# A change to a kernel

A Trainium2 kernel in Tile for eight cores. Each change is traced through the code before it is run; then its result is given, and at the end why.

## The inputs

From the reference program:

~~~python
D_MODEL = 2048
BATCH = 1
SEQ = 256
DEPTH = 1
PLE_DIM = 256
CONV_WIDTH = D_MODEL // 2
CONV_K = 3
HG_DK = 128
HG_DV = 128
HG_HEADS = (D_MODEL // 2) // HG_DV
CHUNK = 32
D_FF = ((8 * D_MODEL // 3 + 127) // 128) * 128
LN_EPS = 1e-5
RMS_EPS = 1e-6
ALPHA = (2.0 * DEPTH) ** 0.25
BETA = (8.0 * DEPTH) ** -0.25
MIX_SIZES = (CONV_WIDTH,) * 3 + (HG_HEADS * HG_DK,) * 2 + (HG_HEADS * HG_DV,) * 2 + (D_MODEL,) * 2
MIX_COLS = sum(MIX_SIZES)
kernel_name = "hybrid_conv_hgrn2_macaron_deepnorm"
_drawn_inputs = setup_float32
def setup_float32(seed: int = 0) -> dict:
    key = jax.random.key(0)
    ks = jax.random.split(key, 18)
    nrm = lambda k, shape, scale: jax.random.normal(k, shape, jnp.float32) * scale
    L = DEPTH
    return {
        "x": nrm(ks[0], (BATCH, SEQ, D_MODEL), 1.0),
        "p": nrm(ks[1], (L, BATCH, SEQ, PLE_DIM), 1.0),
        "ln_g": 1.0 + nrm(ks[2], (L, 4, D_MODEL), 0.02),
        "ln_b": nrm(ks[3], (L, 4, D_MODEL), 0.02),
        "ffn1_w_in": nrm(ks[4], (L, D_MODEL, 2 * D_FF), D_MODEL ** -0.5),
        "ffn1_w_out": nrm(ks[5], (L, D_FF, D_MODEL), BETA * D_FF ** -0.5),
        "mix_w_in": nrm(ks[6], (L, D_MODEL, MIX_COLS), D_MODEL ** -0.5),
        "conv_w": nrm(ks[7], (L, CONV_K, CONV_WIDTH), CONV_K ** -0.5),
        "hg_lower_bound": nrm(ks[8], (L + 1, HG_HEADS * HG_DK), 0.1),
        "hg_norm_w": 1.0 + nrm(ks[9], (L, HG_DV), 0.02),
        "branch_w_conv": nrm(ks[10], (L, CONV_WIDTH, D_MODEL), BETA * CONV_WIDTH ** -0.5),
        "branch_w_hgrn": nrm(ks[11], (L, HG_HEADS * HG_DV, D_MODEL), BETA * (HG_HEADS * HG_DV) ** -0.5),
        "mix_w_out": nrm(ks[12], (L, D_MODEL, D_MODEL), BETA * D_MODEL ** -0.5),
        "ffn2_w_in": nrm(ks[13], (L, D_MODEL, 2 * D_FF), D_MODEL ** -0.5),
        "ffn2_w_out": nrm(ks[14], (L, D_FF, D_MODEL), BETA * D_FF ** -0.5),
        "ple_w_gate": nrm(ks[15], (L, D_MODEL, D_MODEL), D_MODEL ** -0.5),
        "ple_w_proj": nrm(ks[16], (L, PLE_DIM, D_MODEL), BETA * PLE_DIM ** -0.5),
    }
def setup_float32(seed=0):
    import zlib
    import numpy as np
    out = dict(_drawn_inputs(seed))
    spreads = {}
    factors = {'hg_lower_bound': 8.0, 'hg_norm_w': 8.0}
    for name, (base, spread) in spreads.items():
        noise = np.random.default_rng([zlib.crc32(name.encode()), seed]).standard_normal(out[name].shape)
        drawn = base * np.exp(spread * noise) if base else spread * noise
        out[name] = __import__('jax').numpy.asarray(drawn.astype(out[name].dtype))
    for name, factor in factors.items():
        out[name] = (out[name] * factor).astype(out[name].dtype)
    return out
def setup_inputs():
    return {k: jnp.asarray(v).astype(jnp.bfloat16) for k, v in setup_float32(0).items()}
~~~

## The kernel

This version passes the check below.

~~~python
import numpy as np
import ml_dtypes
from concourse import mybir
import concourse.bass as bass
from concourse.kernels.custom_comms import mesh
S8 = ("core_a", "core_b", "hbm")
RG = [list(range(8))]
BF = mybir.dt.bfloat16
I32 = mybir.dt.int32
F32 = mybir.dt.float32
ACT = mybir.ActivationFunctionType
ALU = mybir.AluOpType
AX = mybir.AxisListType.X
ET = mybir.EngineType
ALPHA = 2.0 ** 0.25
LN_EPS = 1e-5
RMS_EPS = 1e-6
FF = 688
KT = [128, 128, 128, 128, 128, 48]
def input_shard_spec():
    return {
        "ffn1_w_out": (None, S8, None),
        "ffn2_w_out": (None, S8, None),
        "conv_w": (None, None, S8),
        "hg_lower_bound": (None, S8),
        "branch_w_conv": (None, None, S8),
        "branch_w_hgrn": (None, None, S8),
        "mix_w_out": (None, S8, None),
        "ple_w_gate": (None, None, S8),
        "ple_w_proj": (None, None, S8),
    }
def _levels():
    s = np.arange(128)[:, None]
    t = np.arange(128)[None, :]
    out = np.full((128, 128), -1.0, np.float32)
    for l in range(7):
        m = 64 >> l
        out[(s // (2 * m) == t // (2 * m)) & ((s // m) % 2 == 0) & ((t // m) % 2 == 1)] = l
    out[s == t] = 7
    return out
def kernel(tc, ins, outs):
    nc = tc.nc
    PE, V, A, G, SP = nc.tensor, nc.vector, nc.scalar, nc.gpsimd, nc.sync
    pid = nc.sync.partition_id()
    pidv = nc.vector.partition_id()
    sync_dep = mybir.DependencyInfo(mybir.DependencyClass.Sync, mybir.DependencyReason.DATA)
    levels_np = _levels().astype(ml_dtypes.bfloat16)
    ident_np = np.eye(128, dtype=np.float32).astype(ml_dtypes.bfloat16)
    levels_d = nc.inline_tensor(levels_np, name="gla_levels")
    ident_d = nc.inline_tensor(ident_np, name="ident_tbl")
    with tc.sbuf_pool(name="wts", bufs=1) as wp, tc.sbuf_pool(name="acts", bufs=1) as ap, \
            tc.sbuf_pool(name="work", bufs=2) as wk, tc.sbuf_pool(name="work1", bufs=1) as w1, \
            tc.psum_pool(name="ps", bufs=1) as pp, \
            tc.manual_schedule(engines={ET.PE, ET.DVE, ET.Activation, ET.Pool, ET.SP}):
        def bank(n, dt=F32):
            return pp.tile([128, 512 if dt == F32 else 1024], dt, name=f"bank{n}", tag=f"bank{n}")
        issued = []
        window = [1600000]
        def wload(out, in_, nbytes):
            i = SP.dma_start(out=out, in_=in_)
            acc = 0
            for prev, n in reversed(issued):
                acc += n
                if acc + nbytes > window[0]:
                    tc.add_manual_dep(i.ins, prev.ins.name, sync_dep, reason="load window")
                    break
            issued.append((i, nbytes))
        x_d = ins["x"][0]
        xraw = [ap.tile([128, 2048], BF, name=f"xraw{h}", tag=f"xraw{h}") for h in range(2)]
        for c in range(2):
            wload(xraw[0][:, c * 1024:(c + 1) * 1024], x_d[0:128, c * 1024:(c + 1) * 1024], 128 * 2048)
        ident = ap.tile([128, 128], BF, name="ident")
        A.dma_start(out=ident[:], in_=ident_d[:, :])
        onesr = ap.tile([128, 128], BF, name="onesr")
        V.memset(onesr[:], 1.0 / 128.0)
        wins = [wp.tile([128, 1408], BF, name=f"win{k}") for k in range(16)]
        for t in wins:
            V.memset(t[:, 1392:1408], 0.0)
        wtail = wp.tile([128, 2048], BF, name="wtail")
        V.memset(wtail[:], 0.0)
        hTs = [ap.tile([128, 6, 128], BF, name=f"hT{h}") for h in range(2)]
        for t in hTs:
            V.memset(t[64:128, 5, :], 0.0)
        masks = ap.tile([128, 8, 128], BF, name="masks")
        lev = wk.tile([128, 128], BF, name="lev", tag="SX")
        A.dma_start(out=lev[:], in_=levels_d[:, :])
        for l in range(8):
            G.tensor_scalar(masks[:, l, :], lev[:], float(l), None, op0=ALU.is_equal)
        raws = [ap.tile([64, 128], BF, name=f"raw_{key}") for key in ("ln_g", "ln_b")]
        craw = ap.tile([6, 128], BF, name="craw")
        praw = ap.tile([128, 2, 256], BF, name="praw")
        def load_small():
            for key, raw in zip(("ln_g", "ln_b"), raws):
                wload(raw[:], ins[key][0].rearrange("l (j p) -> (l j) p", p=128), 20000)
            wload(craw[0:3, :], ins["conv_w"][0], 10000)
            wload(craw[3:5, :], ins["hg_lower_bound"][:, :], 10000)
            wload(craw[5:6, :], ins["hg_norm_w"][:, :], 10000)
        def load_small2():
            wload(praw[:], ins["p"][0, 0].rearrange("(h t) c -> t h c", h=2), 128 * 1024)
        def load_ffn(n, otags):
            w_in = ins[f"ffn{n}_w_in"][0]
            w_out = ins[f"ffn{n}_w_out"][0]
            wout = []
            for k in range(16):
                t = wins[k]
                if n == 2:
                    window[0] = 730000
                if n == 1 and k == 2:
                    wload(xraw[1][:], x_d[128:256, :], 128 * 4096)
                wload(t[:, 0:704], w_in[k * 128:(k + 1) * 128, bass.ds(pid * FF, 704)], 128 * 1408)
                wload(t[:, 704:1392], w_in[k * 128:(k + 1) * 128, 5504:11008][:, bass.ds(pid * FF, FF)], 128 * 1376)
            if n == 2:
                window[0] = 800000
            for k in range(6):
                t = wtail if k == 5 else wp.tile([128, 2048], BF, name=f"wout{n}_{k}", tag=otags[k])
                if n == 1 and k == 2:
                    load_small()
                for c in range(1 if k == 5 else 2):
                    w = 2048 if k == 5 else 1024
                    wload(t[:KT[k], c * w:(c + 1) * w], w_out[k * 128:k * 128 + KT[k], c * w:(c + 1) * w], KT[k] * w * 2)
                wout.append(t)
            return wins, wout
        def load_mix():
            w = ins["mix_w_in"][0]
            res = {}
            secs = w[:, 0:7168].rearrange("p (s n) -> p s n", s=7)
            for nm, lo, hi in (("hg", 3, 7), ("cv", 0, 3), ("gt", 0, 2)):
                ts = []
                for k in range(16):
                    if k % 4 == 0:
                        c = 128 * (hi - lo) if nm != "gt" else 512
                        t = wp.tile([128, 4, c], BF, name=f"mix_{nm}{k // 4}", tag=f"mix_{nm}{k // 4}")
                    if nm == "gt":
                        if k % 4 == 0:
                            for a in range(2):
                                src = w[k * 128:(k + 4) * 128, 7168 + 2048 * a:9216 + 2048 * a][:, bass.ds(pid * 256, 256)]
                                wload(t[:, :, a * 256:(a + 1) * 256], src.rearrange("(k p) b -> p k b", p=128), 256 * 1024)
                    else:
                        src = secs[k * 128:(k + 1) * 128, lo:hi, bass.ds(pid * 128, 128)]
                        wload(t[:, k % 4, :].rearrange("p (a b) -> p a b", a=hi - lo), src, 128 * c * 4)
                    ts.append(t[:, k % 4, :])
                res[nm] = ts
            return res
        def load_rows(key, nk, cols, tag):
            per = 2048 // cols
            ts = []
            for i in range((nk + per - 1) // per):
                n = min(per, nk)
                t = wp.tile([128, n, cols], BF, name=f"w_{key}{i}", tag=tag[i])
                if n > 1:
                    for c in range(0, n, n // 2):
                        r0 = (i * per + c) * 128
                        wload(t[:, c:c + n // 2], ins[key][0, r0:r0 + n * 64, :].rearrange("(k p) n -> p k n", p=128), n * 64 * cols * 2)
                else:
                    for c in range(0, cols, cols // 2):
                        wload(t[:, 0, c:c + cols // 2], ins[key][0, i * 128:(i + 1) * 128, c:c + cols // 2], 64 * cols * 2)
                ts += [t[:, k, :] for k in range(n)]
            return ts
        def mm(dst, lhsT, rhs, start, stop):
            PE.matmul(dst, lhsT, rhs, start=start, stop=stop)
        def a2a(h, send, recv):
            mesh.tile_mesh_alltoall_device(tc, recv, send, replica_groups=RG, stream=f"s{h}")
        def allgather(h, dst, mine, pat="R p f -> S p R f"):
            mesh.tile_mesh_allgather_device(tc, dst, mine, pat, replica_groups=RG, stream=f"s{h}")
        def ffn_k(h, banks, k, x, ms=range(11)):
            for m in ms:
                bk = banks[m // 4]
                mm(bk[:, (m % 4) * 128:(m % 4 + 1) * 128], wins[k][:, m * 128:(m + 1) * 128], x(k),
                   k == 0 and m % 4 == 0, k == 15 and m in (3, 7, 10))
        def ffn_end(h, banks, k0, x, hook=None):
            for ms in (range(0, 4), range(4, 8), range(8, 11)):
                for k in range(k0, 16):
                    ffn_k(h, banks, k, x, ms)
                if ms[0] == 0 and hook is not None:
                    hook()
        def ffn_act(h, banks, hook=None):
            hT = hTs[h]
            sa = w1.tile([128, 6, 128], F32, name="sa", tag="D")
            v3 = lambda t: t.rearrange("p (a b) -> p a b", b=128)
            A.activation(sa[:, 0:4, :].rearrange("p a b -> p (a b)"), banks[0][:], ACT.Silu)
            A.activation(sa[:, 4, :], banks[1][:, 0:128], ACT.Silu)
            A.activation(sa[0:64, 5, :], banks[1][0:64, 128:256], ACT.Silu)
            V.tensor_mul(hT[0:64, 0:3, :], sa[0:64, 0:3, :], v3(banks[1][64:128, 128:512]))
            V.tensor_mul(hT[64:128, 0:2, :], sa[64:128, 0:2, :], v3(banks[1][0:64, 256:512]))
            if hook is not None:
                hook()
            V.tensor_mul(hT[0:64, 3:6, :], sa[0:64, 3:6, :], v3(banks[2][64:128, 0:384]))
            V.tensor_mul(hT[64:128, 2:5, :], sa[64:128, 2:5, :], v3(banks[2][0:64, 0:384]))
        def down_q(h, q, send, lhs, rhs, nk, engs, bn, scale=None):
            b = bank(bn)
            for k in range(nk):
                for j in range(4):
                    mm(b[:, j * 128:(j + 1) * 128], lhs(k, q * 4 + j), rhs(k), k == 0 and j == 0, k == nk - 1 and j == 3)
            dst = send[:, :, q * 4:(q + 1) * 4, :].rearrange("p s j t -> p j s t")
            src = b[:].rearrange("p (j s t) -> p j s t", j=4, s=8)
            if engs[q] == "v":
                if scale is None:
                    V.tensor_copy(dst, src)
                else:
                    V.tensor_scalar(dst, src, scale, None, op0=ALU.mult)
            else:
                A.activation(dst, src, ACT.Copy, scale=1.0 if scale is None else scale)
        def ffn_down_q(h, q, send, w, engs, bn):
            down_q(h, q, send, lambda k, j: w[1][k][:, j * 128:(j + 1) * 128], lambda k: hTs[h][:, k, :], 6, engs, bn)
        def down_pairs(send, w, bns, hook=None):
            db = [bank(n) for n in bns]
            k01, k25 = (0, 1), (2, 3, 4, 5)
            for n, (q, ks) in enumerate(((0, k01), (1, k01), (2, k01), (3, k01), (0, k25), (1, k25), (2, k25), (3, k25))):
                for k in ks:
                    for j in range(4):
                        mm(db[q][:, j * 128:(j + 1) * 128], w[1][k][:, (q * 4 + j) * 128:(q * 4 + j + 1) * 128], hTs[1][:, k, :],
                           k == 0 and j == 0, k == 5 and j == 3)
                if n == 2 and hook is not None:
                    hook()
                if 5 in ks:
                    dst = send[:, :, q * 4:(q + 1) * 4, :].rearrange("p s j t -> p j s t")
                    src = db[q][:].rearrange("p (j s t) -> p j s t", j=4, s=8)
                    if q < 3:
                        A.copy(dst, src)
                    else:
                        V.tensor_copy(dst[:, 0:2], src[:, 0:2])
                        A.copy(dst[:, 2:4], src[:, 2:4])
        recvs = [ap.tile([128, 8, 256], BF, name=f"recv{h}") for h in range(2)]
        xalls = [ap.tile([128, 8, 256], BF, name=f"xall{h}") for h in range(2)]
        yalls = [ap.tile([128, 8, 256], BF, name=f"yall{h}", tag=f"yall{h}") for h in range(0)]
        def new_send():
            return wk.tile([128, 8, 16, 16], BF, name="send", tag="send")
        def rs(h, send):
            a2a(h, send[:].rearrange("p s j t -> p s (j t)"), recvs[h][:])
        def ln_sum(h, pe=None):
            if pe is not None:
                r0 = bank(pe)[:, 0:256]
                for r in range(8):
                    mm(r0, ident[:], recvs[h][:, r, :], r == 0, r == 7)
                return r0
            rv = recvs[h][:].rearrange("p r f -> p (r f)")
            r2 = w1.tile([128, 1024], BF, name="r2", tag="r2")
            V.tensor_add(r2[:], rv[:, 0:1024], rv[:, 1024:2048])
            r1 = w1.tile([128, 512], BF, name="r1", tag="SM")
            V.tensor_add(r1[:], r2[:, 0:512], r2[:, 512:1024])
            r0 = w1.tile([128, 256], F32, name="r0")
            V.tensor_add(r0[:], r1[:, 0:256], r1[:, 256:512])
            return r0[:]
        def ln_y(r0, scale, axh):
            y = wk.tile([128, 2, 256], F32, name="y")
            V.scalar_tensor_tensor(y[:, 0, :], r0, scale, axh[:].rearrange("p j t -> p (j t)"), op0=ALU.mult, op1=ALU.add)
            return y
        def ln_stats(h, y, act=False):
            st = wk.tile([128, 2, 16], F32, name="st")
            yr = y[:].rearrange("p a (j t) -> p a t j", j=16)
            if act:
                A.activation(y[:, 1, :], y[:, 0, :], ACT.Square)
                V.tensor_reduce(st[:, 0, :], yr[:, 0], op=ALU.add, axis=AX)
                V.tensor_reduce(st[:, 1, :], yr[:, 1], op=ALU.add, axis=AX)
            else:
                V.tensor_mul(y[:, 1, :], y[:, 0, :], y[:, 0, :])
                V.tensor_reduce(st[:], yr, op=ALU.add, axis=AX)
            return st
        def ln_mm(st, bn):
            b = bank(bn)
            PE.matmul(b[:, 0:32], onesd[:], st[:].rearrange("p a t -> p (a t)"), start=True, stop=True)
            return b
        bc = lambda v: v.unsqueeze(1).to_broadcast([128, 16, 16])
        bj = lambda v: v.unsqueeze(2).to_broadcast([128, 16, 16])
        def ln_head(y, b):
            s2 = wk.tile([128, 4, 16], F32, name="s2")
            mean, v_, r_, t_ = (s2[:, i, :] for i in range(4))
            V.tensor_copy(mean, b[:, 0:16])
            V.scalar_tensor_tensor(t_, b[:, 0:16], -1.0, mean, op0=ALU.mult, op1=ALU.mult)
            V.tensor_add(v_, b[:, 16:32], t_)
            A.activation(r_, v_, ACT.Abs_reciprocal_sqrt, bias=epsl[:])
            return mean, r_
        def ln_mid(y, mr, li):
            yn = wk.tile([128, 16, 16], F32, name="yn")
            V.tensor_sub(yn[:], y[:, 0, :].rearrange("p (j t) -> p j t", j=16), bc(mr[0]))
            V.tensor_mul(yn[:], yn[:], bj(lng[:, li, :]))
            return yn
        def ln_tail(yn, mr, li):
            V.tensor_mul(yn[:], yn[:], bc(mr[1]))
            yb = wk.tile([128, 16, 16], BF, name="yb")
            dst = yb[:].rearrange("p t j -> p j t") if li == 2 else yb[:]
            V.tensor_tensor(dst, yn[:], bj(lnb[:, li, :]), op=ALU.add)
            return yb
        def ln_apply(h, y, b, li):
            mr = ln_head(y, b)
            yn = ln_mid(y, mr, li)
            return ln_tail(yn, mr, li), yn
        def ln_resid(h, yn, li):
            a = ap.tile([128, 16, 16], F32, name=f"ax{li}_{h}", tag=f"axn{h}{li % 2}")
            V.scalar_tensor_tensor(a[:], yn[:], ALPHA, bj(lnba[:, li, :]), op0=ALU.mult, op1=ALU.add)
            return a
        def ln_finish(h, y, b, li):
            yb, yn = ln_apply(h, y, b, li)
            allgather(h, xalls[h][:], yb[:].rearrange("p j t -> p (j t)"))
            return ln_resid(h, yn, li) if li < 2 else None
        xf = [lambda j, h=h: xalls[h][:, :, j * 16:(j + 1) * 16] for h in range(2)]
        ffn1 = load_ffn(1, [f"wout{k}" for k in range(5)])
        def warm(n, bn):
            b = bank(bn)
            for _ in range(n):
                PE.matmul(b[:, 0:128], onesr[:], onesr[:], start=True, stop=True)
        warm(28, 5)
        xT = [ap.tile([128, 16, 128], BF, name=f"xT{h}", tag=f"yall{h}") for h in range(2)]
        def x_transpose(h):
            for q in range(2):
                b = bank(6 + q, BF)
                for j in range(8):
                    PE.transpose(b[:, j * 128:(j + 1) * 128], xraw[h][:, (q * 8 + j) * 128:(q * 8 + j + 1) * 128], ident[:])
                dst = xT[h][:, q * 8:(q + 1) * 8, :].rearrange("p a b -> p (a b)")
                (V.tensor_copy if q == 0 else A.copy)(dst, b[:])
        x0 = [lambda j, h=h: xT[h][:, j, :] for h in range(2)]
        x_transpose(0)
        bks = [[bank(3 * h + i) for i in range(3)] for h in range(2)]
        sends = [new_send(), None]
        def down_ko(send, w, k, dbk):
            for j in range(16):
                mm(dbk[j // 4][:, (j % 4) * 128:(j % 4 + 1) * 128], w[1][k][:, j * 128:(j + 1) * 128], hTs[0][:, k, :],
                   k == 0 and j % 4 == 0, k == 5 and j % 4 == 3)
        BK = (2, 3, 5, 7, 9, 12, 14)
        for step in range(16):
            if step < 14:
                ffn_k(0, bks[0], step, x0[0])
            elif step == 14:
                ffn_end(0, bks[0], 14, x0[0])
            if step == 1:
                warm(12, 5)
                x_transpose(1)
            if step in BK:
                ffn_k(1, bks[1], BK.index(step), x0[1])
        ffn_act(0, bks[0])
        ffn_k(1, bks[1], 7, x0[1])
        dbk = [bank(n) for n in (0, 1, 2, 6)]
        for k in range(6):
            down_ko(sends[0], ffn1, k, dbk)
            if k < 3:
                ffn_k(1, bks[1], 8 + k, x0[1])
        for q in range(4):
            dst = sends[0][:, :, q * 4:(q + 1) * 4, :].rearrange("p s j t -> p j s t")
            (V.tensor_copy if q % 2 == 0 else A.copy)(dst, dbk[q][:].rearrange("p (j s t) -> p j s t", j=4, s=8))
        rs(0, sends[0])
        cst = ap.tile([128, 8], F32, name="cst")
        lng = ap.tile([128, 4, 16], F32, name="lng")
        lnb = ap.tile([128, 4, 16], F32, name="lnb")
        lnba = ap.tile([128, 4, 16], F32, name="lnba")
        lbt = ap.tile([128, 6], F32, name="lbt")
        normw = cst[:, 5:6]
        fA, fB, lbn = lbt[:, 2:3], lbt[:, 3:4], lbt[:, 4:5]
        epsr = ap.tile([128, 1], F32, name="epsr")
        V.memset(epsr[:], RMS_EPS)
        epsl = ap.tile([128, 1], F32, name="epsl")
        V.memset(epsl[:], LN_EPS)
        scr = ap.tile([128, 1], F32, name="scr")
        def act_set(fn):
            A.activation(scr[:], epsr[:], fn)
        SILU, RSQ = ACT.Silu, ACT.Abs_reciprocal_sqrt
        onesd = ap.tile([128, 128], F32, name="onesd")
        V.memset(onesd[:], 1.0 / 2048.0)
        axs = [ap.tile([128, 16, 16], F32, name=f"ax0_{h}", tag=f"axn{h}1") for h in range(2)]
        def prep_consts():
            b = bank(7, BF)
            b2 = b[:, 512:1024]
            for i, raw in enumerate(raws):
                PE.transpose(b2[:, i * 64:(i + 1) * 64], raw[:], ident[:64, :64])
            PE.transpose(b2[:, 128:134], craw[:], ident[:6, :6])
            for h in range(2):
                V.tensor_scalar(axs[h][:], xT[h][:, :, bass.ds(pidv * 16, 16)], ALPHA, None, op0=ALU.mult)
            for i, dst in enumerate((lng, lnb)):
                V.tensor_copy(dst[:].rearrange("p a b -> p (a b)"), b2[:, i * 64:(i + 1) * 64])
            V.tensor_copy(cst[:, 0:6], b2[:, 128:134])
            V.tensor_scalar(lnba[:], lnb[:], ALPHA, None, op0=ALU.mult)
            V.tensor_sub(lbt[:, 0:1], cst[:, 3:4], cst[:, 4:5])
            A.activation(lbt[:, 1:2], lbt[:, 0:1], ACT.Tanh, scale=0.5)
            V.tensor_scalar(lbt[:, 2:3], lbt[:, 1:2], 0.25, 0.75, op0=ALU.mult, op1=ALU.add)
            V.tensor_scalar(lbt[:, 3:4], lbt[:, 1:2], -0.25, 0.25, op0=ALU.mult, op1=ALU.add)
            V.tensor_scalar(lbt[:, 4:5], lbt[:, 1:2], 0.25, -0.25, op0=ALU.mult, op1=ALU.add)
        prep_consts()
        ffn_k(1, bks[1], 11, x0[1])
        ffn_end(1, bks[1], 12, x0[1])
        r0 = ln_sum(0, pe=7)
        yy = []
        def stats0():
            yy.append(ln_y(r0, 0.5, axs[0]))
            act_set(RSQ)
            yy.append(ln_stats(0, yy[0], act=True))
        ffn_act(1, bks[1], stats0)
        y0, st0 = yy
        sends[1] = new_send()
        ax1 = [None, None]
        def ln1():
            ax1[0] = ln_finish(0, y0, ln_mm(st0, 3), 0)
            act_set(SILU)
        down_pairs(sends[1], ffn1, (0, 1, 2, 6), ln1)
        rs(1, sends[1])
        window[0] = 1050000
        mixw = load_mix()
        window[0] = 900000
        bwc = load_rows("branch_w_conv", 8, 256, ["wout0"])
        bwh = load_rows("branch_w_hgrn", 8, 256, ["wout1"])
        wmo = load_rows("mix_w_out", 2, 2048, ["wout2", "wout3"])
        ffn2 = load_ffn(2, ["mix_hg0", "mix_hg1", "mix_hg2", "mix_hg3", "mix_gt0"])
        load_small2()
        wpj = load_rows("ple_w_proj", 2, 256, ["mix_cv0"])
        wg = load_rows("ple_w_gate", 16, 256, ["mix_gt2", "mix_gt3"])
        class Half:
            pass
        HS = [Half(), Half()]
        def group(nm, h, k0, k1):
            n = 3 if nm == "cv" else 4
            o = HS[h]
            if k0 == 0:
                setattr(o, nm, bank({"hg": (0, 0), "cv": (1, 7), "gt": (6, 6)}[nm][h]))
            bk = getattr(o, nm)
            for k in range(k0, k1):
                for m in range(n):
                    mm(bk[:, m * 128:(m + 1) * 128], mixw[nm][k][:, m * 128:(m + 1) * 128], xf[h](k),
                       k == 0 and m == 0, k == 15 and m == n - 1)
        def gla_act(h):
            o, b0 = HS[h], HS[h].hg
            o.suf = w1.tile([128, 128], F32, name="suf")
            o.pre = w1.tile([128, 128], F32, name="pre")
            V.memset(o.suf[:], 1.0)
            th = w1.tile([128, 128], F32, name="th")
            o.kq = wk.tile([128, 2, 128], BF, name="kq")
            A.activation(th[:], b0[:, 128:256], ACT.Tanh, scale=0.5)
            A.activation(o.pre[:], th[:], ACT.Identity, scale=fB, bias=fA)
            A.activation(o.kq[:, 1, :], b0[:, 0:128], ACT.Silu)
            A.activation(o.kq[:, 0, :], th[:], ACT.Identity, scale=lbn, bias=fB)
            o.vT = w1.tile([128, 128], BF, name="vT")
            A.copy(o.vT[:], b0[:, 256:384])
            o.sg = wk.tile([128, 128], F32, name="sg")
            A.activation(o.sg[:], b0[:, 384:512], ACT.Silu)
        def gla_levels(h, lo, hi):
            o = HS[h]
            if lo == 0:
                o.KD = wk.tile([128, 6, 128], BF, name="KD")
                o.QD = wk.tile([128, 7, 128], BF, name="QD")
                V.tensor_mul(o.QD[:, 0, :], o.pre[:], o.kq[:, 1, :])
            for l in range(lo, hi):
                m = 1 << l
                sv = o.suf[:].rearrange("p (n w) -> p n w", w=2 * m)
                pv = o.pre[:].rearrange("p (n w) -> p n w", w=2 * m)
                bcd = [128, 64 // m, m]
                if l < 6 or h == 0:
                    V.tensor_mul(sv[:, :, 0:m], sv[:, :, 0:m], pv[:, :, 2 * m - 1:2 * m].to_broadcast(bcd))
                if l < 6 or h == 1:
                    V.tensor_mul(pv[:, :, m:2 * m], pv[:, :, m:2 * m], pv[:, :, m - 1:m].to_broadcast(bcd))
                if l < 6:
                    V.tensor_mul(o.KD[:, l, :], o.suf[:], o.kq[:, 0, :])
                    V.tensor_mul(o.QD[:, l + 1, :], o.pre[:], o.kq[:, 1, :])
                else:
                    o.x = ap.tile([128, 128], BF, name=f"kx{h}")
                    V.tensor_mul(o.x[:], (o.suf, o.pre)[h][:], o.kq[:, h, :])
        def gla_v(h):
            o = HS[h]
            tb = bank((7, 0)[h], BF)
            PE.transpose(tb[:, 0:128], o.vT[:], ident[:])
            o.v = ap.tile([128, 128], BF, name=f"v{h}")
            A.copy(o.v[:], tb[:, 0:128])
        def gla_scores(h):
            o = HS[h]
            s0, s1 = bank((3, 5)[h]), bank((4, 0)[h])
            o.SM = w1.tile([128, 8, 128], BF, name="SM", tag="D")
            for l in range(8):
                sb = s0 if l < 4 else s1
                kk = o.kq[:, 0, :] if l in (6, 7) else o.KD[:, 5 - l, :]
                qq = o.kq[:, 1, :] if l == 7 else o.QD[:, 6 - l, :]
                mm(sb[:, (l % 4) * 128:(l % 4 + 1) * 128], kk, qq, True, True)
            if h == 1:
                o.ob = bank(1)
                mm(o.ob[:, 128:256], HS[0].x[:], o.x[:], True, True)
            for c, sb in ((0, s0), (1, s1)):
                sl = slice(c * 4, c * 4 + 4)
                V.tensor_mul(o.SM[:, sl, :].rearrange("p a b -> p (a b)"), sb[:], masks[:, sl, :].rearrange("p a b -> p (a b)"))
            if h == 1:
                o.SX = wk.tile([128, 128], BF, name="SX")
                A.copy(o.SX[:], o.ob[:, 128:256])
        def gla_out(h):
            o = HS[h]
            if h == 0:
                o.ob = bank(5)
            for l in range(8):
                mm(o.ob[:, 0:128], o.v[:], o.SM[:, l, :], l == 0, l == 7 and h == 0)
            if h == 1:
                mm(o.ob[:, 0:128], HS[0].v[:], o.SX[:], False, True)
            o.o2 = wk.tile([128, 128], BF, name="o2")
            A.activation(o.o2[:], o.ob[:, 0:128], ACT.Square)
            o.on = w1.tile([128, 128], F32, name="on")
            V.scalar_tensor_tensor(o.on[:], o.ob[:, 0:128], normw, o.sg[:], op0=ALU.mult, op1=ALU.mult)
        def gla_norm(h):
            o = HS[h]
            mm(o.ob[:, 256:384], onesr[:], o.o2[:], True, True)
            rs_ = w1.tile([128, 128], F32, name="rs")
            A.activation(rs_[:], o.ob[:, 256:384], ACT.Abs_reciprocal_sqrt, bias=epsr[:])
            V.tensor_mul(o.ysend[:, 1, :], o.on[:], rs_[:])
            o.yall = ap.tile([128, 8, 256], BF, name="yall", tag=f"yall{h}")
            allgather(h, o.yall[:], o.ysend[:].rearrange("p a b -> p (a b)"))
        def conv(h):
            o, b1 = HS[h], HS[h].cv
            o.ysend = wk.tile([128, 2, 128], BF, name="ysend")
            cc = w1.tile([128, 384], F32, name="cc", tag="r2")
            A.copy(cc[:], b1[:, 0:384])
            o.u = ap.tile([128, 130], F32, name=f"u{h}")
            if h == 0:
                G.memset(o.u[:, 0:2], 0.0)
            else:
                G.tensor_copy(o.u[:, 0:2], HS[0].u[:, 128:130])
            G.tensor_mul(o.u[:, 2:130], cc[:, 128:256], cc[:, 256:384])
            o.cc = cc
        def conv_taps(h):
            o, cc = HS[h], HS[h].cc
            cvt = w1.tile([128, 3, 128], F32, name="cvt", tag="SM")
            for i in range(3):
                A.activation(cvt[:, i, :], o.u[:, i:i + 128], ACT.Copy, scale=cst[:, i:i + 1])
            G.tensor_add(cvt[:, 0, :], cvt[:, 0, :], cvt[:, 1, :])
            G.tensor_add(cvt[:, 0, :], cvt[:, 0, :], cvt[:, 2, :])
            G.tensor_mul(o.ysend[:, 0, :], cvt[:, 0, :], cc[:, 0:128])
        def gates(h):
            o = HS[h]
            o.tg = wk.tile([128, 4, 128], F32, name="tg")
            A.activation(o.tg[:].rearrange("p a b -> p (a b)"), o.gt[:], ACT.Tanh, scale=0.5)
        def branch_mm(h, g):
            o = HS[h]
            bb = bank((2, (5, 0)[h])[g])
            wt = (bwc, bwh)[g]
            for jj in range(2):
                for r in range(8):
                    mm(bb[:, jj * 128:(jj + 1) * 128], wt[r][:, jj * 128:(jj + 1) * 128],
                       o.yall[:, r, g * 128:(g + 1) * 128], r == 0, r == 7)
            if g == 0:
                o.mg2 = w1.tile([128, 512], F32, name="mg2", tag="SM")
            sl = slice(g * 256, g * 256 + 256)
            V.scalar_tensor_tensor(o.mg2[:, sl], o.tg[:].rearrange("p a b -> p (a b)")[:, sl], 1.0, bb[:, 0:256], op0=ALU.add, op1=ALU.mult)
        def branch_end(h):
            o = HS[h]
            o.mg = wk.tile([128, 2, 128], BF, name="mg")
            V.tensor_add(o.mg[:].rearrange("p a b -> p (a b)"), o.mg2[:, 0:256], o.mg2[:, 256:512])
        def mixout(h, engs):
            o = HS[h]
            send = new_send()
            for q in range(4):
                down_q(h, q, send, lambda k, j: wmo[k][:, j * 128:(j + 1) * 128], lambda k: o.mg[:, k, :], 2, engs,
                       ((1, 3, 4, 2), (0, 5, 4, 1))[h][q], 0.5)
            rs(h, send)
        group("hg", 0, 0, 16)
        r1 = ln_sum(1, pe=2)
        gla_act(0)
        act_set(RSQ)
        y1 = ln_y(r1, 0.5, axs[1])
        st1 = ln_stats(1, y1)
        group("cv", 0, 0, 8)
        b1 = ln_mm(st1, 7)
        mr1 = ln_head(y1, b1)
        yn1 = ln_mid(y1, mr1, 0)
        yb1 = ln_tail(yn1, mr1, 0)
        allgather(1, xalls[1][:], yb1[:].rearrange("p j t -> p (j t)"))
        gla_levels(0, 0, 7)
        group("cv", 0, 8, 16)
        gla_v(0)
        conv(0)
        conv_taps(0)
        warm(16, 3)
        group("hg", 1, 0, 10)
        gla_scores(0)
        group("hg", 1, 10, 16)
        gla_out(0)
        group("gt", 0, 0, 3)
        gla_norm(0)
        act_set(SILU)
        gla_act(1)
        ax1[1] = ln_resid(1, yn1, 0)
        group("gt", 0, 3, 16)
        gla_v(1)
        gates(0)
        act_set(RSQ)
        gla_levels(1, 0, 3)
        branch_mm(0, 0)
        branch_mm(0, 1)
        branch_end(0)
        gla_levels(1, 3, 6)
        group("cv", 1, 0, 5)
        mixout(0, "aaaa")
        gla_levels(1, 6, 7)
        group("cv", 1, 5, 12)
        gla_scores(1)
        group("cv", 1, 12, 16)
        conv(1)
        group("gt", 1, 0, 1)
        gla_out(1)
        conv_taps(1)
        y0 = ln_y(ln_sum(0, pe=3), 1.0, ax1[0])
        st0 = ln_stats(0, y0, act=True)
        gla_norm(1)
        group("gt", 1, 1, 5)
        ax2 = [None, None]
        ax2[0] = ln_finish(0, y0, ln_mm(st0, 4), 1)
        group("gt", 1, 5, 16)
        act_set(SILU)
        gates(1)
        act_set(RSQ)
        branch_mm(1, 0)
        branch_mm(1, 1)
        branch_end(1)
        fb = ((7, 6, 3), (0, 4, 5))
        bks = [[bank(n) for n in fb[0]], None]
        mixout(1, "aaaa")
        for k in range(5):
            ffn_k(0, bks[0], k, xf[0])
        y1 = ln_y(ln_sum(1), 1.0, ax1[1])
        st1 = ln_stats(1, y1)
        for k in range(5, 9):
            ffn_k(0, bks[0], k, xf[0])
        ax2[1] = ln_finish(1, y1, ln_mm(st1, 2), 1)
        act_set(SILU)
        for k in range(9, 12):
            ffn_k(0, bks[0], k, xf[0])
        ffn_end(0, bks[0], 12, xf[0])
        ffn_act(0, bks[0])
        act_set(RSQ)
        bks[1] = [bank(n) for n in fb[1]]
        wgs = []
        for i in range(2):
            t = wp.tile([128, 8, 256], BF, name=f"wgs{i}", tag=f"wout{i}")
            for k in range(8):
                wgs.append(t[:, k, :])
        sends = [new_send(), None]
        ffn_k(1, bks[1], 0, xf[1])
        ffn_k(1, bks[1], 1, xf[1])
        dbk = [bank(n) for n in (1, 2, 7, 6)]
        kb = 2
        for k, n in enumerate((0, 0, 0, 0, 0, 0)):
            down_ko(sends[0], ffn2, k, dbk)
            for _ in range(n):
                ffn_k(1, bks[1], kb, xf[1])
                kb += 1
        for q in range(4):
            dst = sends[0][:, :, q * 4:(q + 1) * 4, :].rearrange("p s j t -> p j s t")
            (V.tensor_copy if q % 2 == 0 else A.copy)(dst, dbk[q][:].rearrange("p (j s t) -> p j s t", j=4, s=8))
        rs(0, sends[0])
        ffn_k(1, bks[1], kb, xf[1])
        kb += 1
        ax3 = [None, None]
        pT = ap.tile([128, 2, 2, 128], BF, name="pT")
        bp = bank(3, BF)
        for hh in range(2):
            for c in range(2):
                PE.transpose(bp[:, (hh * 2 + c) * 128:(hh * 2 + c + 1) * 128], praw[:, hh, c * 128:(c + 1) * 128], ident[:])
        A.copy(pT[:].rearrange("p a b c -> p (a b c)"), bp[:, 0:512])
        act_set(SILU)
        for j in range(16):
            A.activation(wgs[j], wg[j], ACT.Copy, scale=lng[:, 2, j:j + 1])
        for _ in range(2):
            ffn_k(1, bks[1], kb, xf[1])
            kb += 1
        pjs = []
        for h in range(2):
            b = bank((7, 2)[h])
            for c in range(2):
                mm(b[:, 0:256], pT[:, h, c, :], wpj[c], c == 0, c == 1)
            pj = wk.tile([128, 256], F32, name="pj")
            V.tensor_scalar(pj[:], b[:, 0:256], 0.5, None, op0=ALU.mult)
            pjs.append(pj)
        lgb = wk.tile([128, 16, 33], BF, name="lgb", tag="QD")
        G.memset(lgb[:], 0.0)
        G.tensor_copy(lgb[:, :, 0], lng[:, 2, :])
        G.tensor_copy(lgb[:, :, 32], lnb[:, 2, :])
        while kb < 8:
            ffn_k(1, bks[1], kb, xf[1])
            kb += 1
        y0 = ln_y(ln_sum(0), 0.5, ax2[0])
        st0 = ln_stats(0, y0)
        ffn_end(1, bks[1], 8, xf[1])
        ffn_act(1, bks[1])
        act_set(RSQ)
        def ln3():
            ax3[0] = ln_finish(0, y0, ln_mm(st0, 3), 2)
            act_set(SILU)
        out = outs[0][0]
        x3 = [xalls[h][:].rearrange("p r f -> p (r f)").rearrange("p (n j) -> p n j", j=16) for h in range(2)]
        fgb = ap.tile([128, 2, 256], BF, name="fgb")
        rgb = wk.tile([128, 2, 256], BF, name="rgb", tag="QD")
        rgs = wk.tile([128, 2, 256], F32, name="rgs", tag="tg")
        for i, key in enumerate(("ln_g", "ln_b")):
            wload(fgb[:, i, :], ins[key][0, 3:4, bass.ds(pid * 256, 256)].to_broadcast([128, 256]), 128 * 512)
            wload(rgb[:, i, :], ins[key][0, 2:3, bass.ds(pid * 256, 256)].to_broadcast([128, 256]), 128 * 512)
            V.tensor_scalar(rgs[:, i, :], rgb[:, i, :], ALPHA * (2.0 - i), None, op0=ALU.mult)
        def ple(h):
            b = bank((3, 7)[h])
            b2 = bank((5, 2)[h], BF)
            xr = wk.tile([128, 2, 128], BF, name="xr")
            V.tensor_copy(xr[:], x3[h][:, :, bass.ds(pidv * 2, 2)].rearrange("p n j -> p j n"))
            tp = w1.tile([128, 256], F32, name="tp", tag="SM")
            y = wk.tile([128, 2, 256], F32, name="y")
            fs = wk.tile([128, 2, 2], F32, name="fs")
            for c in range(2):
                sl = slice(c * 128, (c + 1) * 128)
                for j in range(16):
                    mm(b[:, sl], x3[h][:, :, j], wg[j][:, sl], j == 0, j == 15)
                    if j == 7:
                        PE.transpose(b2[:, sl], xr[:, c, :], ident[:])
                A.activation(tp[:, sl], b[:, sl], ACT.Tanh, scale=0.5)
                V.scalar_tensor_tensor(tp[:, sl], tp[:, sl], 1.0, pjs[h][:, sl], op0=ALU.add, op1=ALU.mult)
                V.scalar_tensor_tensor(y[:, 0, sl], b2[:, sl], ALPHA, tp[:, sl], op0=ALU.mult, op1=ALU.add, accum_out=fs[:, c, 0:1])
                A.activation(y[:, 1, sl], y[:, 0, sl], ACT.Square, accum_out=fs[:, c, 1:2])
            fr = ap.tile([128, 16, 2], F32, name=f"fr{h}")
            allgather(h, fr[:].rearrange("p (r c) a -> p r (c a)", r=8), fs[:].rearrange("p c a -> p (c a)"))
            return y, fr
        def ple_folded(h, rw, between):
            bs = (bank(7), bank(1))
            b2 = bank(2, BF)
            xr = wk.tile([128, 2, 128], BF, name="xr")
            V.tensor_copy(xr[:], x3[h][:, :, bass.ds(pidv * 2, 2)].rearrange("p n j -> p j n"))
            between()
            tp = w1.tile([128, 256], F32, name="tp", tag="SM")
            y = wk.tile([128, 2, 256], F32, name="y")
            fs = wk.tile([128, 2, 2], F32, name="fs")
            u = w1.tile([128, 256], F32, name="u3", tag="r2")
            col = wk.tile([128, 2], F32, name="col")
            dg = w1.tile([128, 8, 16], F32, name="dg", tag="D")
            srv = sr[:].rearrange("p r (a t) -> p a r t", a=3)
            A.copy(rw[0:1], srv[0:1, 0])
            A.copy(rw[32:33], srv[32:33, 2])
            for i, sc in ((0, 1.0), (1, 0.5)):
                V.scalar_tensor_tensor(dg[:], srv[:, i], sc, ident[:].rearrange("p (r t) -> p r t", r=8),
                                       op0=ALU.mult, op1=ALU.mult, accum_out=col[:, i:i + 1])
            for c in range(2):
                sl = slice(c * 128, (c + 1) * 128)
                for j in range(16):
                    mm(bs[c][:, 0:128], x3[h][:, :, j], wgs[j][:, sl], j == 0, False)
                    if j == 7:
                        PE.transpose(b2[:, sl], xr[:, c, :], ident[:])
            V.scalar_tensor_tensor(u[:], b2[:, 0:256], col[:, 0:1], rgs[:, 0, :], op0=ALU.add, op1=ALU.mult)
            V.scalar_tensor_tensor(u[:], u[:], col[:, 1:2], rgs[:, 1, :], op0=ALU.mult, op1=ALU.add)
            for c in range(2):
                sl = slice(c * 128, (c + 1) * 128)
                mm(bs[c][:, 0:128], rw[:].rearrange("p r t -> p (r t)"), crow[:, sl], False, True)
                A.activation(tp[:, sl], bs[c][:, 0:128], ACT.Tanh, scale=col[:, 1:2])
            for c in range(2):
                sl = slice(c * 128, (c + 1) * 128)
                V.scalar_tensor_tensor(tp[:, sl], tp[:, sl], 1.0, pjs[h][:, sl], op0=ALU.add, op1=ALU.mult)
                V.scalar_tensor_tensor(y[:, 0, sl], u[:, sl], 1.0, tp[:, sl], op0=ALU.mult, op1=ALU.add, accum_out=fs[:, c, 0:1])
                if c == 0:
                    A.activation(y[:, 1, sl], y[:, 0, sl], ACT.Square, accum_out=fs[:, c, 1:2])
                else:
                    last = V.scalar_tensor_tensor(y[:, 1, sl], y[:, 0, sl], 1.0, y[:, 0, sl], op0=ALU.mult, op1=ALU.mult, accum_out=fs[:, c, 1:2])
            fr = ap.tile([128, 16, 2], F32, name=f"fr{h}")
            allgather(h, fr[:].rearrange("p (r c) a -> p r (c a)", r=8), fs[:].rearrange("p c a -> p (c a)"))
            return y, fr, last
        def final_stats(fr):
            s8 = wk.tile([128, 8], F32, name="s8")
            sm, m, q, v, r = s8[:, 0:2], s8[:, 2:3], s8[:, 3:4], s8[:, 4:5], s8[:, 5:6]
            V.tensor_reduce(sm, fr[:].rearrange("p n a -> p a n"), op=ALU.add, axis=AX)
            V.scalar_tensor_tensor(q, s8[:, 0:1], -1.0, s8[:, 0:1], op0=ALU.mult, op1=ALU.mult)
            V.tensor_scalar(m, s8[:, 0:1], 1.0 / 2048.0, None, op0=ALU.mult)
            V.scalar_tensor_tensor(v, s8[:, 1:2], 2048.0, q, op0=ALU.mult, op1=ALU.add)
            A.activation(r, v, ACT.Abs_reciprocal_sqrt, scale=1.0 / 2048.0 ** 2, bias=epsl[:])
            return m, r
        falls = [None, None]
        def final(h, y, mr):
            m, r = mr
            V.scalar_tensor_tensor(y[:, 1, :], y[:, 0, :], m, fgb[:, 0, :], op0=ALU.subtract, op1=ALU.mult)
            fo = wk.tile([128, 256], BF, name="fo")
            V.scalar_tensor_tensor(fo[:], y[:, 1, :], r, fgb[:, 1, :], op0=ALU.mult, op1=ALU.add)
            fall = ap.tile([128, 2048], BF, name=f"fall{h}", tag=f"xraw{h}")
            allgather(h, fall[:].rearrange("p (r f) -> p r f", r=8), fo[:])
            falls[h] = fall
        def store(h, after=None):
            i = SP.dma_start(out=out[h * 128:(h + 1) * 128, :], in_=falls[h][:])
            if after is not None:
                tc.add_manual_dep(i.ins, after.ins.name, sync_dep, reason="small gather first")
        sends[1] = new_send()
        down_pairs(sends[1], ffn2, (7, 6, 1, 2), ln3)
        rs(1, sends[1])
        f0 = ple(0)
        r0 = bank(0)[:, 0:256]
        for r in range(6):
            mm(r0, ident[:], recvs[1][:, r, :], r == 0, r == 5)
        axr = wk.tile([128, 256], F32, name="axr", tag="pj")
        V.tensor_add(axr[:], recvs[1][:, 6, :], recvs[1][:, 7, :])
        V.scalar_tensor_tensor(axr[:], axr[:], 0.5, ax2[1][:].rearrange("p j t -> p (j t)"), op0=ALU.mult, op1=ALU.add)
        y16 = wk.tile([128, 16, 16], BF, name="yb")
        V.scalar_tensor_tensor(y16[:].rearrange("p t j -> p j t"), r0.rearrange("p (j t) -> p j t", j=16), 0.5, axr[:].rearrange("p (j t) -> p j t", j=16),
                               op0=ALU.mult, op1=ALU.add)
        allgather(1, xalls[1][:], y16[:].rearrange("p t j -> p (t j)"))
        y1 = wk.tile([128, 2, 256], F32, name="y")
        V.scalar_tensor_tensor(y1[:, 0, :], r0, 0.5, axr[:], op0=ALU.mult, op1=ALU.add)
        st1 = ln_stats(1, y1, act=True)
        act_set(RSQ)
        cb = bank(6)
        for j in range(12):
            mm(cb[0:33, 0:256], lgb[:, j, :], wg[j], j == 0, False)
        b1 = ln_mm(st1, 4)
        for j in range(12, 16):
            mm(cb[0:33, 0:256], lgb[:, j, :], wg[j], False, j == 15)
        crow = wk.tile([33, 256], BF, name="crow", tag="kq")
        rw = wk.tile([33, 8, 16], BF, name="rw", tag="kq")
        V.memset(rw[:], 0.0)
        fin0 = final_stats(f0[1])
        ns = wk.tile([128, 3, 16], F32, name="ns")
        nt = wk.tile([128, 2, 16], F32, name="nt")
        V.tensor_scalar(ns[:, 0, :], b1[:, 0:16], -1.0, None, op0=ALU.mult)
        V.scalar_tensor_tensor(nt[:, 0, :], b1[:, 0:16], 1.0, ns[:, 0, :], op0=ALU.mult, op1=ALU.mult)
        V.scalar_tensor_tensor(nt[:, 1, :], b1[:, 16:32], LN_EPS, nt[:, 0, :], op0=ALU.add, op1=ALU.add)
        A.activation(ns[:, 1, :], nt[:, 1, :], ACT.Abs_reciprocal_sqrt)
        V.scalar_tensor_tensor(ns[:, 2, :], nt[:, 1, :], 0.0, ns[:, 1, :], op0=ALU.max, op1=ALU.mult)
        sr = wk.tile([128, 8, 48], F32, name="sr", tag="KD")
        allgather(1, sr[:], ns[:].rearrange("p a t -> p (a t)"))
        A.copy(crow[:], cb[0:33, 0:256])
        act_set(SILU)
        f1 = ple_folded(1, rw, lambda: final(0, f0[0], fin0))
        act_set(RSQ)
        store(0, f1[2])
        final(1, f1[0], final_stats(f1[1]))
        store(1)
~~~

## The check

Each version is built for the chip and then run in the instruction-level simulator with its race detector on. The run must end, and the outputs must be finite and agree with the reference within bounds. A version can fail by a data race, a semaphore race, a deadlock, NaN or inf, wrong values, a read of memory that it has not written, or a refusal by the build. The simulator fills memory that was never written with NaN and refuses most reads of bytes that still belong to an earlier tile. Tile gives a tile its slot at its first write; tiles of one tag take their slots in the order in which the code first writes them, while other ready work may be reordered; a deadlock over slots is found when the kernel is built. The race detector takes semaphore waits and drains, with what follows from them, as order. Queue order serves between TensorE's matmuls and transposes, except in the row-tile case below; on another engine it does not order a compute instruction's write after an earlier compute instruction's read, whatever the distance. It also counts as data races, when nothing orders them, two engines on one PSUM bank and 32-partition quadrant, reads included; two matmuls from different row tiles of one tiling mode into one bank and quadrant; and two Pool instructions in which different Q7 cores both read or both write the same 16 partitions, the cores being counted from each operand's start partition. A wait on an engine's compute instruction covers its earlier compute instructions. Most reads of SBUF or PSUM bytes last written under another tensor's name are refused, padding included.

## Change 1, to the kernel above

~~~diff
--- before.py
+++ after.py
@@ -683,7 +683,7 @@
             wload(fgb[:, i, :], ins[key][0, 3:4, bass.ds(pid * 256, 256)].to_broadcast([128, 256]), 128 * 512)
             wload(rgb[:, i, :], ins[key][0, 2:3, bass.ds(pid * 256, 256)].to_broadcast([128, 256]), 128 * 512)
             V.tensor_scalar(rgs[:, i, :], rgb[:, i, :], ALPHA * (2.0 - i), None, op0=ALU.mult)
-        def ple(h):
+        def ple(h, hook):
             b = bank((3, 7)[h])
             b2 = bank((5, 2)[h], BF)
             xr = wk.tile([128, 2, 128], BF, name="xr")
@@ -697,13 +697,15 @@
                     mm(b[:, sl], x3[h][:, :, j], wg[j][:, sl], j == 0, j == 15)
                     if j == 7:
                         PE.transpose(b2[:, sl], xr[:, c, :], ident[:])
+                if c == 1:
+                    st = hook()
                 A.activation(tp[:, sl], b[:, sl], ACT.Tanh, scale=0.5)
                 V.scalar_tensor_tensor(tp[:, sl], tp[:, sl], 1.0, pjs[h][:, sl], op0=ALU.add, op1=ALU.mult)
                 V.scalar_tensor_tensor(y[:, 0, sl], b2[:, sl], ALPHA, tp[:, sl], op0=ALU.mult, op1=ALU.add, accum_out=fs[:, c, 0:1])
                 A.activation(y[:, 1, sl], y[:, 0, sl], ACT.Square, accum_out=fs[:, c, 1:2])
             fr = ap.tile([128, 16, 2], F32, name=f"fr{h}")
             allgather(h, fr[:].rearrange("p (r c) a -> p r (c a)", r=8), fs[:].rearrange("p c a -> p (c a)"))
-            return y, fr
+            return y, fr, st
         def ple_folded(h, rw, between):
             bs = (bank(7), bank(1))
             b2 = bank(2, BF)
@@ -770,20 +772,22 @@
         sends[1] = new_send()
         down_pairs(sends[1], ffn2, (7, 6, 1, 2), ln3)
         rs(1, sends[1])
-        f0 = ple(0)
-        r0 = bank(0)[:, 0:256]
-        for r in range(6):
-            mm(r0, ident[:], recvs[1][:, r, :], r == 0, r == 5)
-        axr = wk.tile([128, 256], F32, name="axr", tag="pj")
-        V.tensor_add(axr[:], recvs[1][:, 6, :], recvs[1][:, 7, :])
-        V.scalar_tensor_tensor(axr[:], axr[:], 0.5, ax2[1][:].rearrange("p j t -> p (j t)"), op0=ALU.mult, op1=ALU.add)
-        y16 = wk.tile([128, 16, 16], BF, name="yb")
-        V.scalar_tensor_tensor(y16[:].rearrange("p t j -> p j t"), r0.rearrange("p (j t) -> p j t", j=16), 0.5, axr[:].rearrange("p (j t) -> p j t", j=16),
-                               op0=ALU.mult, op1=ALU.add)
-        allgather(1, xalls[1][:], y16[:].rearrange("p t j -> p (t j)"))
-        y1 = wk.tile([128, 2, 256], F32, name="y")
-        V.scalar_tensor_tensor(y1[:, 0, :], r0, 0.5, axr[:], op0=ALU.mult, op1=ALU.add)
-        st1 = ln_stats(1, y1, act=True)
+        def last_sum():
+            r0 = bank(0)[:, 0:256]
+            for r in range(6):
+                mm(r0, ident[:], recvs[1][:, r, :], r == 0, r == 5)
+            axr = wk.tile([128, 256], F32, name="axr", tag="pj")
+            V.tensor_add(axr[:], recvs[1][:, 6, :], recvs[1][:, 7, :])
+            V.scalar_tensor_tensor(axr[:], axr[:], 0.5, ax2[1][:].rearrange("p j t -> p (j t)"), op0=ALU.mult, op1=ALU.add)
+            y16 = wk.tile([128, 16, 16], BF, name="yb")
+            V.scalar_tensor_tensor(y16[:].rearrange("p t j -> p j t"), r0.rearrange("p (j t) -> p j t", j=16), 0.5, axr[:].rearrange("p (j t) -> p j t", j=16),
+                                   op0=ALU.mult, op1=ALU.add)
+            allgather(1, xalls[1][:], y16[:].rearrange("p t j -> p (t j)"))
+            y1 = wk.tile([128, 2, 256], F32, name="y")
+            V.scalar_tensor_tensor(y1[:, 0, :], r0, 0.5, axr[:], op0=ALU.mult, op1=ALU.add)
+            return ln_stats(1, y1, act=True)
+        f0 = ple(0, last_sum)
+        st1 = f0[2]
         act_set(RSQ)
         cb = bank(6)
         for j in range(12):
~~~

### Trace

1. The diff, hunk by hunk.
- Hunk 1: `ple(h)` becomes `ple(h, hook)`. No buffer changes.
- Hunk 2: when `c == 1`, after the 16 gate matmuls and the `xr` transpose, `st = hook()` runs before that trip's Tanh. `ple` now returns `y, fr, st`.
- Hunk 3: the block from `r0 = bank(0)` to `ln_stats` moves from after `ple(0)` into `last_sum()`, run as the hook. It touches PSUM bank 0, `recvs[1]`, `ax2[1]`, `xalls[1]` and the tags `pj` (`axr`), `yb` (`y16`), `y` (`y1`) and `st`. `st1` comes from `f0[2]`.

2. Emission order, run by hand.
- Trip c=0: 16 gate matmuls into `b[:, 0:128]` (bank 3), one transpose into bank 5, Tanh, three vector or scalar steps that fill `tp`, `y`, `fs`.
- Trip c=1: 16 matmuls into `b[:, 128:256]`, a transpose, then the hook: six matmuls into bank 0, `V.tensor_add(axr...)`, `V.scalar_tensor_tensor(axr...)`, the `y16` write, the gather on `s1`, the `y1` write, then Square and two reductions.
- Only after that come the c=1 Tanh, the `tp` update that reads `pjs[0][:, 128:256]`, the `y` write and the second Square. Last come `fr` and its gather on `s0`.

3. Are the Python names valid? `last_sum` is defined before `ple(0, last_sum)`. `ax2[1]` and `recvs` exist. `st` is bound on c=1, before the return. `final_stats(f0[1])` still gets `fr`, and `final(0, f0[0], fin0)` still gets `y`. `ple` has only this one call; half 1 uses `ple_folded`. Nothing is left unbound.

4. PSUM: does bank 0 collide with banks 3 and 5? `bank(0)` last held the first third of `bks[1]`, which `ffn_act(1, bks[1])` read before `down_pairs`. `ple(0)` uses `bank(3)` and `bank(5)`; the next allocations, `bank(6)` for `cb` and bank 4 for `ln_mm(st1, 4)`, remain later. The hook's matmuls share no bank with the unread half of `b`, so the longer lifetimes of banks 3 and 5 cross no new tile.

5. Tag `y`, two slots. The tiles in first-write order are the half-0 `y0`, the `y` in `ple` (written on c=0, before the hook), then `y1`. `y1` needs the slot of `y0`, whose last reader is `ln_mid` inside `ln3`, emitted in `down_pairs`. The `y` in `ple`, still to be written on c=1, sits in the other slot. `ple_folded`'s `y` is fourth, as before. The slot is free when `y1` needs it.

6. Tags `yb` and `st`, two slots each. `y16` follows half 0's third-norm `yb`, so it replaces the `yb` before that, sent by half 1's earlier `ln_finish`. `st1` follows `st0`, read by `ln_mm(st0, 3)` in `ln3`, and displaces the `st` before it. Both older tiles finished long before.

7. Tag `pj`, the remaining pool tag. `pj = wk.tile([128, 256], F32, name="pj")` has no explicit tag, so it defaults to `pj`. `wk` is opened with `bufs=2`. Three tiles share it:
- `pjs[0]`, written first, slot 0.
- `pjs[1]`, written second, slot 1.
- `axr`, `tag="pj"`, third, which needs one of those two back.

8. Which readers hold the two slots when `axr` is first written? `pjs[1]` is read by `pjs[h][:, sl]` in `ple_folded(1, ...)`, much later, and `ple_folded` depends on `axr` through `y16`, `xalls[1]` and `sr`. It cannot give its slot back first. `pjs[0]` is read twice in `ple(0)`: for columns 0:128 on c=0, and for columns 128:256 on c=1. In the earlier version both reads preceded `V.tensor_add(axr[:], ...)`. Now the second read is emitted after it.

9. Can `axr`'s add wait for that read? Both are instructions on the vector queue: the add is `V.tensor_add(axr[:], recvs[1][:, 6, :], ...)`, the read is `V.scalar_tensor_tensor(tp[:, sl], tp[:, sl], 1.0, pjs[h][:, sl], ...)`. The release of `pjs[0]` depends on all its accessors, the c=1 read included. So the add waits for an instruction that stands behind it in the same queue. The Trainium skill states that the VectorE queue is strict FIFO, so a later instruction cannot overtake the blocked one at run time.

10. Could the scheduler lift the c=1 read ahead of the add? The data dependencies alone would permit it: the c=1 Tanh reads bank 3 and needs nothing from the hook. But the kernel opens `tc.manual_schedule(engines={ET.PE, ET.DVE, ET.Activation, ET.Pool, ET.SP})`, which names DVE, so the vector order is the written one. The whole body is interleaved by hand on that basis. The implementation of `manual_schedule` is not printed; this is the one place where a different outcome remains open.

11. Remaining tags: `tp` takes `SM` on c=0, and the hook allocates nothing from `SM`, since it does not call `ln_sum`. `fs` and `xr` also stay single in this region. `fr`, the `ap` tile first written here, has its own slot. No second slot cycle appears.

12. Collectives: the `xalls[1]` gather now precedes the `fr` gather, on separate streams `s1` and `s0`, in the same program on all eight cores. On `s1` it still follows `rs(1, sends[1])` and precedes the `sr` gather. `ple(0)` reads `xalls[0]` only, so no read meets the new gather early.

13. Weighing. The one fault is the `pj` tag: `axr` needs the slot of `pjs[0]`, whose last reader is now emitted behind `axr`'s first write on the vector engine, and the other slot is held until `ple_folded`. With the written order kept, this is a cycle on every schedule, and a deadlock over slots is found at build. The forecast is a deadlock, with the doubt limited to whether the scheduler may move the c=1 read.

Verdict before the run: it deadlocks (chance of passing: 5 in 100).

### Result

The version deadlocked.

~~~text
concourse.bass_interp.DeadlockException: Deadlock detected!
Tile axr_2695 (needed by I-2696, InstTensorTensor from kernel.py::780) is waiting for a slot of tag 'pj' of pool 'work' (bufs=2); all of that tag's slots are held by pj_2350, pj_2355.
If the tiles on a line above must be live at the same time, raise bufs= for their tag or give some of them another tag.
Core 0, ins I-2697, InstTensorScalarPtr from kernel.py::781 deadlocked waiting for instruction I-2696, InstTensorTensor from kernel.py::780 to complete in instruction I-2697
Core 0, ins I-2699, InstTensorScalarPtr from kernel.py::783 deadlocked waiting for instruction I-2697, InstTensorScalarPtr from kernel.py::781 to complete in instruction I-2699
Core 0, ins I-2704, InstRemoteDMABroadcastHostgenTriggerAnt from custom_comms/mesh.py::144 deadlocked waiting for instruction I-2699, InstTensorScalarPtr from kernel.py::783 to complete in instruction I-2704
Core 0, ins I-2705, InstRemoteWaitInc from custom_comms/mesh.py::156 deadlocked waiting for instruction I-2704, InstRemoteDMABroadcastHostgenTriggerAnt from custom_comms/mesh.py::144 to complete in instruction I-2705
Core 0, ins I-2707, InstTensorScalarPtr from kernel.py::787 deadlocked waiting for instruction I-2697, InstTensorScalarPtr from kernel.py::781 to complete in instruction I-2707
Core 0, ins I-2707, InstTensorScalarPtr from kernel.py::787 deadlocked waiting for instruction I-2699, InstTensorScalarPtr from kernel.py::783 to start in instruction I-2707
Core 0, ins I-2709, InstActivation from kernel.py::252 deadlocked waiting for instruction I-2707, InstTensorScalarPtr from kernel.py::787 to complete in instruction I-2709
Core 0, ins I-2710, InstTensorReduce from kernel.py::253 deadlocked waiting for instruction I-2707, InstTensorScalarPtr from kernel.py::787 to complete in instruction I-2710
[cut]
~~~

## Trying a fix

Steps 8, 9 and 13 found it: `axr_2695`, first written by I-2696 at line 780, waits for tag `pj` (bufs=2), held by `pj_2350` and `pj_2355`. The repair must give `axr` a slot whose readers precede it; tag `tg` supplies one without enlarging the pool.

~~~diff
--- before.py
+++ after.py
@@ -777,5 +777,5 @@
             for r in range(6):
                 mm(r0, ident[:], recvs[1][:, r, :], r == 0, r == 5)
-            axr = wk.tile([128, 256], F32, name="axr", tag="pj")
+            axr = wk.tile([128, 256], F32, name="axr", tag="tg")
             V.tensor_add(axr[:], recvs[1][:, 6, :], recvs[1][:, 7, :])
             V.scalar_tensor_tensor(axr[:], axr[:], 0.5, ax2[1][:].rearrange("p j t -> p (j t)"), op0=ALU.mult, op1=ALU.add)
~~~

Tag `tg` has two slots of 2048 bytes. `rgs` is its third tile and keeps one; `axr`, fourth and 1024 bytes, gets the other, whose gate readers ended in the branch products. No later `tg` tile exists, so no new cycle or space arises. What the deadlock may have hidden is a fault in the new order of the `s1` and `s0` gathers; both run alike on all cores, so that weighs little. Chance of passing: 88 in 100.

The patched version passed the check.

The run confirms that a `tg` slot ends the deadlock and that the swapped order of the `s1` and `s0` gathers passes the check; the patched version was not run on a chip. The patch cures the fault and keeps the whole hook. It gives up the spare `tg` slot, so a later `tg` tile would need a new count. Placing `hook()` after the c=1 read of `pjs[0]` would be another place, at the price of part of the move.

## Why change 1 failed

The deciding rule comes from the check's text: a tile takes its slot at its first write, and tiles of one tag are first written in the written order. A slot can therefore be handed on only when every read of its old tile can finish without the new one. Before the change, `f0 = ple(0)` was written out in full ahead of `axr`, so both reads of `pjs[0]` came first.

On a chip. The build stops while the instructions are being ordered, so no program exists and nothing reaches a chip.

The trace in hindsight. Steps 7 to 9 decided it. The result also settles step 10's doubt for this kernel: had the c=1 read been lifted ahead of the add, the slot of `pjs[0]` would have come free. The code of `tc.manual_schedule` is not printed, so this is read from the deadlock alone.

Steps 5, 6 and 12 hold: the patched version changes only the tag of `axr`, and it passes with the `y`, `yb` and `st` slots and the gathers as the trace describes them.

To carry over. When a block that first writes a tile is moved into the middle of another routine, list for each of its tags the tiles holding the slots, and check that every remaining read of the one to be released can still finish without the new tile's first write. On the engine of that write, where the written order is kept, the read must be written earlier; on another engine it must not wait for that write, directly or through other instructions.
